# Front phase start-up reworked: sum of squares moved off the tensor engine's per-slab path, first two weight tiles interleaved, and their raw sums evacuated before the RMS scale is known

A Trainium2 kernel in raw Bass, reviewed for correctness before it was run.

## The reference

~~~python
import jax, jax.numpy as jnp
from jax import lax
import numpy as np
D_MODEL = 2048
BATCH = 1
SEQ = 1024
DEPTH = 1
DEC_BATCH = 8
DEC_SEQ = 8
PAST_LEN = 8192
PAGE_SIZE = 128
HEAD = 64
D_R = D_MODEL // 2
H_R = D_R // HEAD
R_W = 64
R_A = 64
D_SHIFT = 3 * D_R + R_W + R_A
CHUNK = 128
D_G = D_MODEL // 2
N_GROUPS = 8
GW = D_G // N_GROUPS
N_IN = D_SHIFT + D_R + 3 * D_G + 2 * D_MODEL
RMS_EPS = 1e-6
LN_EPS = 1e-5
GN_EPS = 64e-5
kernel_name = "rwkv7_chunk_sgu_gated_hybrid_step"
def rms_norm(x, g):
    xf = x.astype(jnp.float32)
    y = xf * lax.rsqrt(jnp.mean(xf * xf, axis=-1, keepdims=True) + RMS_EPS)
    return (y * g).astype(x.dtype)
def layer_norm(x, g, b):
    xf = x.astype(jnp.float32)
    mu = jnp.mean(xf, axis=-1, keepdims=True)
    var = jnp.mean(jnp.square(xf - mu), axis=-1, keepdims=True)
    return ((xf - mu) * lax.rsqrt(var + LN_EPS) * g + b).astype(x.dtype)
def wkv7_scan(S0, r, w, k, v, a, b):
    def step(S, inp):
        r_t, w_t, k_t, v_t, a_t, b_t = inp
        Sa = jnp.einsum('bhvk,bhk->bhv', S, a_t)
        S = S * w_t[:, :, None, :] + Sa[..., None] * b_t[:, :, None, :] + v_t[..., None] * k_t[:, :, None, :]
        y = jnp.einsum('bhvk,bhk->bhv', S, r_t)
        return S, y
    xs = tuple(jnp.swapaxes(t, 0, 1) for t in (r, w, k, v, a, b))
    S, ys = lax.scan(step, S0, xs)
    return S, jnp.swapaxes(ys, 0, 1)
def chunk_spatial_mix(vn, sgu_w, sgu_b):
    Bn, T, _ = vn.shape
    L = CHUNK if T % CHUNK == 0 else T
    C = T // L
    vr = vn.reshape(Bn, C, L, N_GROUPS, GW)
    mask = jnp.tril(jnp.ones((L, L), vn.dtype))
    Wm = sgu_w[:, :L, :L] * mask
    s = jnp.einsum('gts,bcsgd->bctgd', Wm, vr) + jnp.transpose(sgu_b[:, :L])[None, None, :, :, None]
    return s.reshape(Bn, T, D_G)
def mixer_layer(h, shift_prev, S0, norm_g, w_in, shift_mu, w0, w2, a0, a2, k_k, k_a, r_k,
                lnx_g, lnx_b, sgu_ln_g, sgu_ln_b, sgu_w, sgu_b, w_proj_a, w_proj_b, w_out):
    Bn, T, _ = h.shape
    xn = rms_norm(h, norm_g)
    z = xn @ w_in
    zs = z[..., :D_SHIFT]
    zs_prev = jnp.concatenate([shift_prev.astype(z.dtype), zs[:, :-1]], axis=1)
    zs_mix = zs + (zs_prev - zs) * shift_mu
    new_shift = zs[:, -1:]
    r, k, v, wd, ad = jnp.split(zs_mix, [D_R, 2 * D_R, 3 * D_R, 3 * D_R + R_W], axis=-1)
    g_r, u, vg, g_g, gate_a, gate_b = jnp.split(
        z[..., D_SHIFT:], [D_R, D_R + D_G, D_R + 2 * D_G, D_R + 3 * D_G, D_R + 3 * D_G + D_MODEL], axis=-1)
    f32 = jnp.float32
    r, k, v, wd, ad = (t.astype(f32) for t in (r, k, v, wd, ad))
    w_log = -jax.nn.softplus(-(w0 + jnp.tanh(wd) @ w2)) - 0.5
    decay = jnp.exp(-jnp.exp(w_log))
    a_gate = jax.nn.sigmoid(a0 + ad @ a2)
    kk = (k * k_k).reshape(Bn, T, H_R, HEAD)
    kk = kk / jnp.maximum(jnp.linalg.norm(kk, axis=-1, keepdims=True), 1e-12)
    k = k * (1.0 + (a_gate - 1.0) * k_a)
    hs = lambda t: t.reshape(Bn, T, H_R, HEAD)
    rh, kh, vh, ah = hs(r), hs(k), hs(v), hs(a_gate)
    S, y = wkv7_scan(S0.astype(f32), rh, hs(decay), kh, vh, -kk, kk * ah)
    mu = jnp.mean(y, axis=-1, keepdims=True)
    var = jnp.mean(jnp.square(y - mu), axis=-1, keepdims=True)
    y = (y - mu) * lax.rsqrt(var + GN_EPS) * lnx_g.reshape(H_R, HEAD) + lnx_b.reshape(H_R, HEAD)
    y = y + jnp.sum(rh * kh * r_k, axis=-1, keepdims=True) * vh
    y = y.reshape(Bn, T, D_R).astype(h.dtype)
    ya = (y * jax.nn.silu(g_r)) @ w_proj_a
    vn = layer_norm(vg, sgu_ln_g, sgu_ln_b)
    s = chunk_spatial_mix(vn, sgu_w, sgu_b)
    yb = (u * s * jax.nn.silu(g_g)) @ w_proj_b
    m = jax.nn.sigmoid(gate_a) * ya + jax.nn.sigmoid(gate_b) * yb
    return h + m @ w_out, new_shift, S, vn
def setup_inputs(seed: int = 0) -> dict:
    key = jax.random.key(seed)
    ks = jax.random.split(key, 32)
    nrm = lambda k, shape, s: jax.random.normal(k, shape, jnp.float32) * s
    return {
        "x_prompt": nrm(ks[0], (BATCH, SEQ, D_MODEL), 1.0),
        "x_sample": nrm(ks[1], (DEC_BATCH, DEC_SEQ, D_MODEL), 1.0),
        "state_wkv": nrm(ks[2], (DEPTH, DEC_BATCH, H_R, HEAD, HEAD), 0.3),
        "state_shift": nrm(ks[3], (DEPTH, DEC_BATCH, 1, D_SHIFT), 1.0),
        "norm_g": 1.0 + nrm(ks[4], (DEPTH, D_MODEL), 0.05),
        "w_in": nrm(ks[5], (DEPTH, D_MODEL, N_IN), D_MODEL ** -0.5),
        "shift_mu": jax.random.uniform(ks[6], (DEPTH, D_SHIFT), jnp.float32, 0.1, 0.9),
        "w0": nrm(ks[7], (DEPTH, D_R), 0.5),
        "w2": nrm(ks[8], (DEPTH, R_W, D_R), 0.5 * R_W ** -0.5),
        "a0": nrm(ks[9], (DEPTH, D_R), 0.1),
        "a2": nrm(ks[10], (DEPTH, R_A, D_R), R_A ** -0.5),
        "k_k": 0.85 + nrm(ks[11], (DEPTH, D_R), 0.05),
        "k_a": 1.0 + nrm(ks[12], (DEPTH, D_R), 0.05),
        "r_k": nrm(ks[13], (DEPTH, H_R, HEAD), 0.1),
        "lnx_g": 1.0 + nrm(ks[14], (DEPTH, D_R), 0.05),
        "lnx_b": nrm(ks[15], (DEPTH, D_R), 0.02),
        "sgu_ln_g": 1.0 + nrm(ks[16], (DEPTH, D_G), 0.05),
        "sgu_ln_b": nrm(ks[17], (DEPTH, D_G), 0.02),
        "sgu_w": nrm(ks[18], (DEPTH, N_GROUPS, CHUNK, CHUNK), CHUNK ** -0.5),
        "sgu_b": 1.0 + nrm(ks[19], (DEPTH, N_GROUPS, CHUNK), 0.1),
        "w_proj_a": nrm(ks[20], (DEPTH, D_R, D_MODEL), D_R ** -0.5),
        "w_proj_b": nrm(ks[21], (DEPTH, D_G, D_MODEL), D_G ** -0.5),
        "w_out": nrm(ks[22], (DEPTH, D_MODEL, D_MODEL), D_MODEL ** -0.5),
        "final_norm_g": 1.0 + nrm(ks[23], (D_MODEL,), 0.05),
    }
def reference(x_prompt, x_sample, state_wkv, state_shift, norm_g, w_in, shift_mu, w0, w2, a0, a2,
              k_k, k_a, r_k, lnx_g, lnx_b, sgu_ln_g, sgu_ln_b, sgu_w, sgu_b, w_proj_a, w_proj_b,
              w_out, final_norm_g):
    hp, hs = x_prompt, x_sample
    wkv_p, shift_p, wkv_s, shift_s, chunk_v_s = [], [], [], [], []
    shift0 = jnp.zeros((BATCH, 1, D_SHIFT), x_prompt.dtype)
    S0 = jnp.zeros((BATCH, H_R, HEAD, HEAD), jnp.float32)
    for l in range(DEPTH):
        lp = (norm_g[l], w_in[l], shift_mu[l], w0[l], w2[l], a0[l], a2[l], k_k[l], k_a[l], r_k[l],
              lnx_g[l], lnx_b[l], sgu_ln_g[l], sgu_ln_b[l], sgu_w[l], sgu_b[l],
              w_proj_a[l], w_proj_b[l], w_out[l])
        hp, sh_p, S_p, _ = mixer_layer(hp, shift0, S0, *lp)
        hs, sh_s, S_s, vn_s = mixer_layer(hs, state_shift[l], state_wkv[l], *lp)
        wkv_p.append(S_p)
        shift_p.append(sh_p)
        wkv_s.append(S_s.astype(state_wkv.dtype))
        shift_s.append(sh_s.astype(state_shift.dtype))
        chunk_v_s.append(vn_s)
    y_prompt = rms_norm(hp, final_norm_g)
    y_sample = rms_norm(hs, final_norm_g)
    return (y_prompt, y_sample, jnp.stack(wkv_p), jnp.stack(shift_p), jnp.stack(wkv_s),
            jnp.stack(shift_s), jnp.stack(chunk_v_s))
_drawn_inputs = setup_inputs
def setup_inputs(seed=0):
    import zlib
    import numpy as np
    out = dict(_drawn_inputs(seed))
    spreads = {}
    factors = {'k_k': 4.522, 'lnx_g': 3.905, 'lnx_b': 8.0, 'sgu_ln_b': 2.882}
    for name, (base, spread) in spreads.items():
        noise = np.random.default_rng([zlib.crc32(name.encode()), seed]).standard_normal(out[name].shape)
        drawn = base * np.exp(spread * noise) if base else spread * noise
        out[name] = __import__('jax').numpy.asarray(drawn.astype(out[name].dtype))
    for name, factor in factors.items():
        out[name] = (out[name] * factor).astype(out[name].dtype)
    return out
~~~

## The kernel before

This version passed the check below.

Parts that the change does not touch are left out, as marked.

~~~python
from contextlib import ExitStack
import concourse.bass as bass
from concourse import mybir
P = 128
D_MODEL, D_R, D_G = 2048, 1024, 1024
KT = D_MODEL // P
KH = D_R // P
HEAD = 64
PAIRS = D_R // P
PROMPT, BATCH, STEPS = 1024, 8, 8
SAMPLE = BATCH * STEPS
TOK = PROMPT + SAMPLE
NCH = 364
TP = 3 * NCH
ZO = 4
ZW = ZO + TP
PAD = TP - TOK
CH = 64
NCHUNK = PROMPT // CH
Q = 128
T_R, T_K, T_V, T_LR, T_GR = 0, 8, 16, 24, 25
T_U, T_VG, T_GG, T_GA, T_GB, NTILE = 33, 41, 49, 57, 73, 89
N_SHIFT = 25
BASE = 16
LEVELS = (16, 32)
RMS_EPS, LN_EPS, GN_EPS = 1e-6, 1e-5, 64e-5
DECAY = 0.6065306597126334
F32, F32R = mybir.dt.float32, mybir.dt.float32r
ALU, ACT = mybir.AluOpType, mybir.ActivationFunctionType
MUL, ADD, SUB = ALU.mult, ALU.add, ALU.subtract
HP = PAIRS // 2
NHALF = 2
NSTEP = NHALF * (NCHUNK + 1)
NFRONT = T_U
NH = 2 * HP
TABLES = {"ident": P, "avg": P, "ones": P, "mask": 3 * CH, "sample_mask": 3 * CH, "hsum": HP * NH,
# ... lines 37 to 70 left out
class Scope:
# ... lines 72 to 74 left out
    def sb(self, name, shape, dt=F32):
        return self.stack.enter_context(self.nc.sbuf_tensor(name, shape, dt))
    def ps(self, name, shape):
        return self.stack.enter_context(self.nc.psum_tensor(name, shape, F32))
    def sem(self, name):
        self.sems.append(self.nc.alloc_semaphore(name))
        return self.sems[-1]
    def clear(self):
        self.nc.clear_and_free_semaphores(self.sems)
        self.nc.all_engine_barrier()
def pieces(ap):
    return ap.rearrange("p (c n) -> p c n", c=3)
class Gemm:
    def __init__(self, nc, sc, tag, wt, kts, xh, xl, koff):
        self.nc, self.wt, self.kts, self.xh, self.xl, self.koff = nc, wt, kts, xh, xl, koff
        self.raw = [sc.sb(f"{tag}_raw{s}", [P, kts * P]) for s in range(2)]
        self.wh = [sc.sb(f"{tag}_wh{s}", [P, kts * P], F32R) for s in range(2)]
        self.wl = [sc.sb(f"{tag}_wl{s}", [P, kts * P], F32R) for s in range(2)]
        self.acc = [sc.ps(f"{tag}_acc{s}", [P, 3, 512]) for s in range(2)]
        self.w_loaded = [sc.sem(f"{tag}_w_loaded{s}") for s in range(2)]
        self.hi_ready = [sc.sem(f"{tag}_hi_ready{s}") for s in range(2)]
        self.lo_ready = [sc.sem(f"{tag}_lo_ready{s}") for s in range(2)]
        self.group_done = [sc.sem(f"{tag}_group_done{s}") for s in range(2)]
        self.evacuated = [sc.sem(f"{tag}_evacuated{s}") for s in range(2)]
        self.x_ready = sc.sem(f"{tag}_x_ready")
    def load(self, sp, g, i, s):
        sp.wait_ge(self.lo_ready[s], i)
        sp.dma_start(self.raw[s][:, :], tile_of(self.wt, g)).then_inc(self.w_loaded[s], 16)
    def split(self, dve, i, s):
        dve.wait_ge(self.w_loaded[s], i * 16 + 16)
        dve.wait_ge(self.group_done[s], i)
        dve.tensor_copy(self.wh[s][:, :], self.raw[s][:, :]).then_inc(self.hi_ready[s], 1)
        dve.wait_ge(self.hi_ready[s], i + 1)
        dve.tensor_tensor(self.wl[s][:, :], self.raw[s][:, :], self.wh[s][:, :].bitcast(F32),
                          SUB).then_inc(self.lo_ready[s], 1)
    def products(self, pe, i, s, before=lambda k: None):
        pe.wait_ge(self.lo_ready[s], i + 1)
        pe.wait_ge(self.evacuated[s], i)
        for k in range(self.kts):
            before(k)
            kx = k + self.koff[s]
            pe.wait_ge(self.x_ready, kx + 1)
            for w, x in ((self.wh, self.xh), (self.wh, self.xl), (self.wl, self.xh)):
                for c in range(3):
                    mm = pe.matmul(self.acc[s][:, c, 0:NCH], w[s][:, k * P:(k + 1) * P],
                                   x[:, kx, c * NCH:(c + 1) * NCH],
                                   start=(k == 0 and w is self.wh and x is self.xh),
                                   stop=(k == self.kts - 1 and w is self.wl))
        mm.then_inc(self.group_done[s], 1)
    def sums(self, s):
        return self.acc[s][:, :, 0:NCH]
def phase_front(nc, xT, norm_g, wt, mu, shiftT, z, rstd_dram, shift_out):
    with ExitStack() as stack:
        sc = Scope(nc, stack)
        xh = sc.sb("fr_xh", [P, KT, TP], F32R)
        xl = sc.sb("fr_xl", [P, KT, TP], F32R)
        gm = Gemm(nc, sc, "fr", wt, KT, xh, xl, (0, 0))
        stage = [sc.sb(f"fr_stage{s}", [P, ZW]) for s in range(2)]
        sqb = [b[:, ZO:ZW] for b in stage]
        g_sb = sc.sb("fr_g", [P, KT])
        eps = sc.sb("fr_eps", [P, 1])
        ones = sc.sb("fr_ones", [P, P])
        rstd = sc.sb("fr_rstd", [P, TP])
        aux = sc.sb("fr_aux", [P, TP])
        mu_sb, zprev = sc.sb("fr_mu", [P, N_SHIFT]), sc.sb("fr_zprev", [P, N_SHIFT, BATCH])
        sh_out = sc.sb("fr_sh_out", [P, N_SHIFT, 1 + BATCH])
        ring = [aux[:, :], rstd[:, :], gm.raw[1][:, 0:TP]]
        R = len(ring)
        x_loaded = [sc.sem(f"fr_x_loaded{n}") for n in range(R)]
        g_loaded, const_ready = sc.sem("fr_g_loaded"), sc.sem("fr_const_ready")
        sq_ready, sq_summed = sc.sem("fr_sq_ready"), sc.sem("fr_sq_summed")
        rt_ready, rstd_ready, xh_ready = sc.sem("fr_rt_ready"), sc.sem("fr_rstd_ready"), sc.sem("fr_xh_ready")
        stored = [sc.sem(f"fr_stored{s}") for s in range(2)]
        sh_ready, diff_ready, gs_ready = sc.sem("fr_sh_ready"), sc.sem("fr_diff_ready"), sc.sem("fr_gs_ready")
        out_ready, extra_stored = sc.sem("fr_out_ready"), sc.sem("fr_extra_stored")
        mu_loaded = sc.sem("fr_mu_loaded")
        x = lambda n: ring[n % R]
        last_col = slice(ZO + PROMPT - 1, ZO + PROMPT + SAMPLE, STEPS)
        first_of_seq = lambda at: slice(at + PROMPT, at + PROMPT + SAMPLE, STEPS)
        with nc.Block() as block:
            @block.sync
            def _(sp):
                sp.dma_start(g_sb[:, :], norm_g).then_inc(g_loaded, 16)
                gm.load(sp, 0, 0, 0)
                for n in range(KT):
                    if n >= R:
                        sp.wait_ge(gm.x_ready, n - R + 1)
                        sp.wait_ge(sq_ready, n - R + 1)
                    sp.dma_start(x(n)[:, 0:TOK], xT[n]).then_inc(x_loaded[n % R], 16)
                sp.dma_start(mu_sb[:, :], mu).then_inc(mu_loaded, 16)
                sp.dma_start(zprev[:, :, :], shiftT).then_inc(mu_loaded, 16)
                sp.wait_ge(gm.x_ready, KT)
                sp.wait_ge(sq_ready, KT)
                for g in range(1, NFRONT):
                    gm.load(sp, g, g // 2, g % 2)
                sp.wait_ge(rstd_ready, 1)
                sp.dma_start(rstd_dram, rstd[:, :]).then_inc(extra_stored, 16)
                sp.wait_ge(sh_ready, N_SHIFT)
                sp.dma_start(shift_out, sh_out[:, :, :]).then_inc(extra_stored, 16)
                sp.wait_ge(extra_stored, 32)
            @block.gpsimd
            def _(pool):
                pool.memset(ones[:, :], 1.0 / D_MODEL).then_inc(const_ready, 1)
                pool.memset(eps[:, :], RMS_EPS).then_inc(const_ready, 1)
                pool.memset(stage[0][:, 0:ZO], 0.0).then_inc(const_ready, 1)
                pool.memset(stage[1][:, 0:ZO], 0.0).then_inc(const_ready, 1)
                for b in ring:
                    pool.memset(b[:, TOK:TP], 0.0).then_inc(const_ready, 1)
            @block.scalar
            def _(act):
                act.wait_ge(const_ready, 4 + R)
                for n in range(KT):
                    act.wait_ge(x_loaded[n % R], 16 * (n // R + 1))
                    if n >= 2:
                        act.wait_ge(sq_summed, n - 1)
                    nc.scalar.activation(sqb[n % 2], x(n), ACT.Square).then_inc(sq_ready, 1)
                act.wait_ge(sq_summed, KT)
                act.wait_ge(gm.x_ready, KT)
                nc.scalar.activation(pieces(rstd[:, :]), gm.sums(1), ACT.Sqrt, bias=eps[:, 0:1]).then_inc(rt_ready, 1)
                for g in range(NFRONT):
                    i, s = g // 2, g % 2
                    if g >= T_GR:
                        act.wait_ge(gm.evacuated[s], i + 1)
                        after(act, out_ready, g)
                        nc.scalar.activation(aux[:, :], stage[s][:, ZO:ZW], ACT.Sigmoid).then_inc(gs_ready, 1)
                    act.wait_ge(out_ready, g + 1)
                    act.dma_start(z[g], stage[s][:, :]).then_inc(stored[s], 16)
                for s in range(2):
                    act.wait_ge(stored[s], 16 * ((NFRONT + 1 - s) // 2))
            @block.vector
            def _(dve):
                gm.split(dve, 0, 0)
                dve.wait_ge(const_ready, 4 + R)
                dve.wait_ge(g_loaded, 16)
                for n in range(KT):
                    dve.wait_ge(x_loaded[n % R], 16 * (n // R + 1))
                    dve.tensor_scalar(xh[:, n, :], x(n), g_sb[:, n:n + 1], None, MUL).then_inc(xh_ready, 1)
                    dve.wait_ge(xh_ready, n + 1)
                    dve.scalar_tensor_tensor(xl[:, n, :], x(n), g_sb[:, n:n + 1], xh[:, n, :].bitcast(F32), MUL,
                                             SUB).then_inc(gm.x_ready, 1)
                gm.split(dve, 0, 1)
                dve.wait_ge(rt_ready, 1)
                dve.reciprocal(rstd[:, :], rstd[:, :]).then_inc(rstd_ready, 1)
                dve.wait_ge(rstd_ready, 1)
                dve.wait_ge(mu_loaded, 32)
                def evacuate(g, i, s):
                    zs = stage[s][:, ZO:ZW]
                    dve.wait_ge(gm.group_done[s], i + 1)
                    after(dve, stored[s], i * 16)
                    dve.tensor_tensor(pieces(zs), gm.sums(s), pieces(rstd[:, :]), MUL).then_inc(gm.evacuated[s], 1)
                    dve.wait_ge(gm.evacuated[s], i + 1)
                    if g < N_SHIFT:
                        dve.tensor_copy(sh_out[:, g, :], stage[s][:, last_col]).then_inc(sh_ready, 1)
                        dve.tensor_tensor(aux[:, :], stage[s][:, ZO - 1:ZW - 1], zs, SUB).then_inc(diff_ready, 1)
                        dve.wait_ge(diff_ready, 2 * g + 1)
                        dve.tensor_tensor(aux[:, first_of_seq(0)], zprev[:, g, :], stage[s][:, first_of_seq(ZO)],
                                          SUB).then_inc(diff_ready, 1)
                        dve.wait_ge(diff_ready, 2 * g + 2)
                        dve.wait_ge(sh_ready, g + 1)
                        dve.scalar_tensor_tensor(zs, aux[:, :], mu_sb[:, g:g + 1], zs, MUL, ADD).then_inc(out_ready, 1)
                    else:
                        dve.wait_ge(gs_ready, g - T_GR + 1)
                        dve.tensor_tensor(zs, zs, aux[:, :], MUL).then_inc(out_ready, 1)
                for g in range(NFRONT):
                    evacuate(g, g // 2, g % 2)
                    if g + 2 < NFRONT:
                        gm.split(dve, g // 2 + 1, g % 2)
            @block.tensor
            def _(pe):
                pe.wait_ge(const_ready, 1)
                def sum_squares(n):
                    pe.wait_ge(sq_ready, n + 1)
                    for c in range(3):
                        mm = pe.matmul(gm.acc[1][:, c, 0:NCH], ones[:, :], sqb[n % 2][:, c * NCH:(c + 1) * NCH],
                                       start=(n == 0), stop=(n == KT - 1))
                    mm.then_inc(sq_summed, 1)
                gm.products(pe, 0, 0, sum_squares)
                pe.wait_ge(rt_ready, 1)
                for g in range(1, NFRONT):
                    gm.products(pe, g // 2, g % 2)
class Stream:
    PIECES = ((0, 364), (364, 364), (728, 360))
    W = 364
    def __init__(self, nc, sc, xT, wt, z, tiles, slots):
        W, sem = self.W, sc.sem
        self.nc, self.xT, self.wt, self.z, self.tiles = nc, xT, wt, z, tiles
        self.nt = len(tiles)
        self.units = self.nt * len(self.PIECES)
        self.slots = slots
        two = lambda name, shape, dt=F32: [sc.sb(f"{name}{s}", shape, dt) for s in range(2)]
        self.xh, self.xl = sc.sb("st_xh", [P, KT, W], F32R), sc.sb("st_xl", [P, KT, W], F32R)
        self.raw = two("st_raw", [P, KT * P])
        self.wh, self.wl = two("st_wh", [P, KT * P], F32R), two("st_wl", [P, KT * P], F32R)
        self.ring = [sc.sb(f"st_ring{n}", [P, W]) for n in range(4)]
        self.stage = two("st_stage", [P, W])
        self.rstd, self.g_sb = sc.sb("st_rstd", [P, TP]), sc.sb("st_g", [P, KT])
        self.acc = [sc.ps(f"st_acc{s}", [P, 512]) for s in range(2)]
        self.w_loaded = [sem(f"st_w_loaded{s}") for s in range(2)]
        self.x_loaded = [sem(f"st_x_loaded{n}") for n in range(4)]
        self.stored = [sem(f"st_stored{s}") for s in range(2)]
        self.g_loaded, self.rstd_loaded = sem("st_g_loaded"), sem("st_rstd_loaded")
        self.hi_ready, self.lo_ready, self.group_done = sem("st_hi_ready"), sem("st_lo_ready"), sem("st_group_done")
        self.evacuated, self.xh_ready, self.x_ready = sem("st_evacuated"), sem("st_xh_ready"), sem("st_x_ready")
        self.x_used = sem("st_x_used")
        self.gate = sc.sb("st_gate", [P, W])
        self.sig_ready, self.gate_ready, self.gated = sem("st_sig_ready"), sem("st_gate_ready"), sem("st_gated")
    def kind(self, u):
        tile = self.tiles[u % self.nt]
        return "silu" if T_GG <= tile < T_GA else "gated" if T_U <= tile < T_VG else "plain"
    def pairs(self, u):
        return sum(self.kind(v) == "gated" for v in range(u))
    def stores(self, u):
        return sum(self.kind(v) != "silu" for v in range(u % 2, u, 2))
    def upto(self, j):
        return self.units * KT * (j + 1) // self.slots
    def steps(self, j):
        return range(self.upto(j - 1) if j else 0, self.upto(j))
    def width(self, u):
        return slice(0, self.PIECES[u // self.nt][1])
    def cols(self, q, at=0):
        return slice(at + self.PIECES[q][0], at + self.PIECES[q][0] + self.PIECES[q][1])
    def renews(self, u):
        return u % self.nt == self.nt - 1 and u // self.nt + 1 < len(self.PIECES)
    def load_weights(self, sp, u):
        if u < self.units:
            after(sp, self.lo_ready, u - 1)
            sp.dma_start(self.raw[u % 2][:, :], self.wt[self.tiles[u % self.nt]]).then_inc(self.w_loaded[u % 2], 16)
    def load_x(self, sp, q, k):
        n = q * KT + k
        after(sp, self.x_ready, n - 3)
        sp.dma_start(self.ring[k % 4][:, 0:self.PIECES[q][1]], self.xT[k, :, self.cols(q)]
                     ).then_inc(self.x_loaded[k % 4], 16)
    def store(self, sp, u):
        if self.kind(u) == "silu":
            return
        sp.wait_ge(self.evacuated, u + 1)
        if self.kind(u) == "gated":
            sp.wait_ge(self.gated, self.pairs(u) + 1)
        first = ZO + self.PIECES[u // self.nt][0]
        sp.dma_start(self.z[self.tiles[u % self.nt], :, first:first + self.W], self.stage[u % 2][:, :]
                     ).then_inc(self.stored[u % 2], 16)
    def sync_start(self, sp, norm_g, rstd_dram, first_of_recurrence):
        self.load_weights(sp, 0)
        sp.dma_start(self.g_sb[:, :], norm_g).then_inc(self.g_loaded, 16)
        for k in range(4):
            self.load_x(sp, 0, k)
# ... lines 321 to 323 left out
        self.load_weights(sp, 1)
        sp.dma_start(self.rstd[:, :], rstd_dram).then_inc(self.rstd_loaded, 16)
        self.load_weights(sp, 2)
        self.load_weights(sp, 3)
# ... lines 328 to 338 left out
    def sync_end(self, sp):
        for s in range(2):
            sp.wait_ge(self.stored[s], 16 * self.stores(self.units + (self.units - s) % 2))
    def x_high(self, act, q, k):
        n, w = q * KT + k, slice(0, self.PIECES[q][1])
        act.wait_ge(self.x_loaded[k % 4], 16 * (n // 4 + 1))
        if q:
            act.wait_ge(self.x_used, (q - 1) * KT + k + 1)
        self.nc.scalar.activation(self.xh[:, k, w], self.ring[k % 4][:, w], ACT.Copy,
                                  scale=self.g_sb[:, k:k + 1]).then_inc(self.xh_ready, 1)
    def high(self, act, u):
        if u < self.units:
            act.wait_ge(self.w_loaded[u % 2], 16 * (u // 2 + 1))
            after(act, self.group_done, u - 1)
            self.nc.scalar.activation(self.wh[u % 2][:, :], self.raw[u % 2][:, :], ACT.Copy).then_inc(self.hi_ready, 1)
    def sigmoid(self, act, u):
        w, n = self.width(u), self.pairs(u)
        act.wait_ge(self.evacuated, u + 1)
        after(act, self.gated, n)
        self.nc.scalar.activation(self.gate[:, w], self.stage[u % 2][:, w], ACT.Sigmoid).then_inc(self.sig_ready, 1)
    def scalar_start(self, act):
        act.wait_ge(self.g_loaded, 16)
        for k in range(KT):
            self.x_high(act, 0, k)
# ... lines 363 to 374 left out
    def x_low(self, dve, q, k):
        w = slice(0, self.PIECES[q][1])
        dve.wait_ge(self.xh_ready, q * KT + k + 1)
        if q and k == KT - 1:
            dve.wait_ge(self.group_done, q * self.nt)
        dve.scalar_tensor_tensor(self.xl[:, k, w], self.ring[k % 4][:, w], self.g_sb[:, k:k + 1],
                                 self.xh[:, k, w].bitcast(F32), MUL, SUB).then_inc(self.x_ready, 1)
    def low(self, dve, u):
        if u < self.units:
            dve.wait_ge(self.hi_ready, u + 1)
            dve.tensor_tensor(self.wl[u % 2][:, :], self.raw[u % 2][:, :], self.wh[u % 2][:, :].bitcast(F32),
                              SUB).then_inc(self.lo_ready, 1)
    def evacuate(self, dve, u):
        w = self.width(u)
        dve.wait_ge(self.group_done, u + 1)
        after(dve, self.stored[u % 2], 16 * self.stores(u))
        dve.tensor_tensor(self.stage[u % 2][:, w], self.acc[u % 2][:, w], self.rstd[:, self.cols(u // self.nt)],
                          MUL).then_inc(self.evacuated, 1)
    def apply_gate(self, dve, u):
        w, n = self.width(u), self.pairs(u)
        gate, out = self.gate[:, w], self.stage[u % 2][:, w]
        dve.wait_ge(self.sig_ready, n + 1)
        dve.tensor_tensor(gate, gate, self.stage[(u - 1) % 2][:, w], MUL).then_inc(self.gate_ready, 1)
        dve.wait_ge(self.gate_ready, n + 1)
        dve.wait_ge(self.evacuated, u + 1)
        dve.tensor_tensor(out, out, gate, MUL).then_inc(self.gated, 1)
    def vector_start(self, dve):
        dve.wait_ge(self.g_loaded, 16)
        for k in range(KT):
            self.x_low(dve, 0, k)
# ... lines 405 to 418 left out
    def tensor_slot(self, pe, j):
        for t in self.steps(j):
            u, k = t // KT, t % KT
            q, s, w = u // self.nt, u % 2, self.width(u)
            if k == 0:
                pe.wait_ge(self.lo_ready, u + 1)
                after(pe, self.evacuated, u - 1)
            if u % self.nt == 0:
                pe.wait_ge(self.x_ready, q * KT + k + 1)
            for wt, x in ((self.wh, self.xh), (self.wl, self.xh), (self.wh, self.xl)):
                mm = pe.matmul(self.acc[s][:, w], wt[s][:, k * P:(k + 1) * P], x[:, k, w],
# ... lines 430 to 432 left out
            if k == KT - 1:
                mm.then_inc(self.group_done, 1)
            elif self.renews(u):
                mm.then_inc(self.x_used, 1)
def phase_mix(nc, a, z, rstd_dram, inv_a, inv_t, yT):
    with ExitStack() as stack:
        sc = Scope(nc, stack)
        sb, sem = sc.sb, sc.sem
        K = 5
        J = CH // BASE
        LANES = 2 * HP * J
        FIRST, LAST = -1, NSTEP + 1
# ... lines 445 to 461 left out
        A_AT, R_AT = (1, 0), (0, 1)
# ... lines 463 to 488 left out
        EE, LL, BB = (E0, E1), (L0, L1), (B0, B1)
        LO, HI = slice(0, HP * CH), slice(HP * CH, 2 * HP * CH)
# ... lines 491 to 516 left out
        NL = len(LEVELS)
# ... lines 518 to 538 left out
        def s_load(sp, i):
# ... lines 540 to 546 left out
            sp.dma_start(v_pad[s][:, :, CH:2 * CH], z[T_V + f:T_V + f + HP, :, tokens(i, ZO)].rearrange("n p c -> p n c")
                         ).then_inc(z_loaded[s], 16)
            sp.dma_start(zlr[s][:, :], z[T_LR, :, tokens(i, ZO)]).then_inc(z_loaded[s], 16)
        def s_gate(sp, i):
            f = HP * half(i)
# ... lines 552 to 587 left out
        def v_bias(dve, e):
            for j in range(2):
                dve.wait_ge(wa_done, 2 * e + j + 1)
                dve.tensor_tensor(swa[:, j, :, :], quarter((E0, L0)[j], LO),
                                  lrb[:, j, pairs(e)].unsqueeze(2).broadcast_to([P, HP, CH]), ADD).then_inc(wab_ready, 1)
        def a_sigmoids(act, e):
            act.wait_ge(wab_ready, 2 * e + 2)
            nc.scalar.activation(swa[:, :, :, :], swa[:, :, :, :], ACT.Sigmoid).then_inc(sig_ready, 1)
        def v_scan(dve, e):
            dve.wait_ge(sig_ready, e + 1)
            dve.tensor_tensor_scan(flat(cum[:, :, :]), resets[is_sample(e)], flat(sw), 0.0, MUL, ADD).then_inc(cum_ready, 1)
        def v_k(dve, e):
            have_z(dve, e)
            after(dve, k_ready, e)
            dve.scalar_tensor_tensor(k2[:, :, :], sa, -1.0, par(1, e), ADD, MUL).then_inc(t1_ready, 1)
            dve.wait_ge(t1_ready, e + 1)
            dve.scalar_tensor_tensor(k2[:, :, :], k2[:, :, :], 1.0, k_of(e), ADD, MUL).then_inc(k2_ready, 1)
        def p_kk(pool, e):
            have_z(pool, e)
# ... lines 607 to 609 left out
        def p_cum1(pool, e):
            pool.wait_ge(cum_ready, e + 1)
            pool.tensor_tensor(sw, cum[:, :, :], sw, SUB).then_inc(cum1_ready, 1)
        def p_rk(pool, e):
            pool.wait_ge(k2_ready, e + 1)
# ... lines 615 to 622 left out
        def a_exps(act, e):
            act.wait_ge(cum_ready, e + 1)
            after(act, bkw_ready, 2 * e)
            after(act, wc_ready, e)
            nc.scalar.activation(ep[:, :, :], cum[:, :, :], ACT.Exp, scale=-DECAY).then_inc(exp_ready, 1)
            nc.scalar.activation(en[:, :, :], cum[:, :, :], ACT.Exp, scale=DECAY).then_inc(exp_ready, 1)
        def a_before(act, e):
            act.wait_ge(cum1_ready, e + 1)
            nc.scalar.activation(em[:, :, :], sw, ACT.Exp, scale=-DECAY).then_inc(exp_ready, 1)
        def a_square(act, e):
            act.wait_ge(kkr_ready, e + 1)
            nc.scalar.activation(sq[:, :, :], kk[:, :, :], ACT.Square).then_inc(sq_ready, 1)
        def t_sumsq(pe, e):
            pe.wait_ge(sq_ready, e + 1)
            pe.wait_ge(wab_ready, 2 * e + 2)
            pe.matmul(bank[L0][:, LO], ones[:, :], flat(sq[:, :, :]), start=True, stop=True).then_inc(ss_done, 1)
        def a_norm(act, e):
            act.wait_ge(ss_done, e + 1)
            after(act, kk_ready, e)
            nc.scalar.activation(rn[:, :, :], quarter(L0, LO), ACT.Sqrt).then_inc(nrm_ready, 1)
        def p_clamp(pool, e):
            pool.wait_ge(nrm_ready, e + 1)
# ... lines 645 to 648 left out
        def t_bonus(pe, e):
            pe.wait_ge(rkp_ready, e + 1)
            pe.wait_ge(wab_ready, 2 * e + 2)
            pe.matmul(bank[E0][:, LO], ones[:, :], flat(rk[:, :, :]), start=True, stop=True).then_inc(bonus_done, 1)
        def v_kk(dve, e):
            dve.wait_ge(rn_ready, e + 1)
# ... lines 655 to 679 left out
        def a_values(act, c):
            act.wait_ge(vt_done, c + 1)
            after(act, s_done, states_at(c - 1))
            nc.scalar.activation(pb(zz, c)[:, :, :], by4(E0), ACT.Copy).then_inc(zv_ready, 1)
        def t_m(pe, c):
            pe.wait_ge(b_ready, c + 1)
# ... lines 686 to 703 left out
        def v_at(dve, c):
# ... lines 705 to 707 left out
            for h in range(2):
                dve.tensor_tensor(pb(at, c)[H2[h], :, :], pb(m, c)[H2[0], :, h, A_AT[h], :], eye, ADD).then_inc(at_ready, 1)
        def v_wc(dve, c):
            src = ep[:, :, :].rearrange("p u (b t) -> p u b t", t=STEPS)[:, :, :, STEPS - 1]
# ... lines 712 to 725 left out
        def p_bonus(pool, c):
            pool.wait_ge(bv_ready, c + 1)
            after(pool, yv_ready, c - 1)
            pool.tensor_tensor(pb(bonus, c)[:, :, :], bv[:, :, :], par(4, c), ADD).then_inc(bonus_ready, 1)
        def t_bkt(pe, c):
            pe.wait_ge(bkw_ready, 2 * c + 2)
# ... lines 732 to 737 left out
        def a_bkt(act, c):
            act.wait_ge(bkt_done, c + 1)
            nc.scalar.activation(pb(bkt, c)[:, :, :], by4(L1), ACT.Copy).then_inc(bkt_ready, 1)
        def s_blocks(sp, c):
            heads = inv_a.rearrange("(u h j) e -> h u (j e)", h=2, j=J)
# ... lines 743 to 751 left out
        def p_inverse(pool, c):
            pool.wait_ge(at_taken, 16 * (c + 1))
            N = BASE - 2
            for j in range(1, BASE - 1):
# ... lines 756 to 761 left out
                pool.tensor_tensor(grown[:, 0:j, j + 1:BASE], grown[:, 0:j, j + 1:BASE], outer[:, 0:j, j + 1:BASE],
                                   ADD).then_inc(step_ready, 1)
            pool.wait_ge(step_ready, (c + 1) * N)
            pool.tensor_copy(upper, grown.rearrange("x i j -> x j i")).then_inc(upper_ready, 1)
# ... lines 766 to 823 left out
        def v_grow(dve, c, n):
# ... lines 825 to 828 left out
            if n < levels(c) - 1:
                dst = split_at(t[:, :, :], b, 0)
                dve.wait_ge(lt_done, 2 * (grown_at(c) + n + 1))
                dve.tensor_tensor(dst, dst, compact(E1, 1, b), ADD).then_inc(lt_ready, 1)
            dst = split_at(pb(tt, c)[:, :, :], b, 1)
            dve.tensor_tensor(dst, dst, compact(E1, 2, b), ADD).then_inc(ltt_ready, 1)
        def t_sample(pe, d):
            pe.wait_ge(sts_loaded, 16 * (d - S0 + 1))
# ... lines 837 to 849 left out
        def a_sample(act, d):
            for h in range(2):
                act.wait_ge(xr_done, 2 * (d - S0) + h + 1)
                for j, at_j in ((0, A_AT[h]), (1, R_AT[h])):
                    nc.scalar.activation(xr[H2[h], :, j, :], by4(LL[h])[H2[h], :, at_j * CH:(at_j + 1) * CH],
                                         ACT.Copy).then_inc(xr_ready, 1)
        def t_rhs(pe, d):
            pe.wait_ge(zv_ready, d + 1)
# ... lines 858 to 877 left out
        def a_rhs(act, d):
            for h in range(2):
                act.wait_ge(x_done, 2 * d + h + 1)
                nc.scalar.activation(xst[H2[h], :, :], quarter(BB[h], LO)[H2[h], :, :], ACT.Copy).then_inc(x_ready, 1)
        def t_u(pe, d):
            pe.wait_ge(x_ready, 2 * d + 2)
            pe.wait_ge(ltt_ready, level_at(d + 1))
            pe.wait_ge(t_loaded, 64 * (d + 1))
# ... lines 886 to 891 left out
        def a_u(act, d):
            for h in range(2):
                act.wait_ge(u_done, 2 * d + h + 1)
                nc.scalar.activation(pb(zz, d)[H2[0], :, H2[h]], quarter(BB[h], LO)[H2[0], :, :], ACT.Copy).then_inc(u_ready, 1)
        def t_y(pe, d):
            pe.wait_ge(u_ready, 2 * d + 2)
# ... lines 898 to 905 left out
        def a_zmask(act, d, b):
            act.wait_ge(u_ready, 2 * d + 2)
            after(act, s_done, states_at(d) + b - 1)
            nc.scalar.activation(zmask[b % 2][:, :, :], pb(zz, d)[:, :, :], ACT.Copy,
                                 scale=rmask[:, b:b + 1]).then_inc(zmask_ready, 1)
        def t_state(pe, d, b):
            values = pb(zz, d)
# ... lines 913 to 933 left out
        def v_state(dve, d, b):
# ... lines 935 to 937 left out
            dve.wait_ge(s_done, n + 1)
            dve.tensor_tensor(state_of(d, b), stw[:, :, :], quarter(B0, LO), ADD).then_inc(st_ready, 1)
        def a_y(act, d):
            act.wait_ge(y_done, d + 1)
            after(act, yo_ready, d)
            nc.scalar.activation(y[:, :, :], quarter(B1, LO), ACT.Copy).then_inc(y_ready, 1)
        def v_sample_y(dve, d):
            dve.wait_ge(y_done, d + 1)
            dve.wait_ge(yo_ready, d)
            dve.tensor_tensor(y[:, :, :], quarter(B1, LO), xr[:, :, 1, :], ADD).then_inc(y_ready, 1)
        def t_mean(pe, d):
            pe.wait_ge(y_ready, d + 1)
            pe.wait_ge(st_ready, states_at(d + 1))
            pe.matmul(bank[B0][:, HI], avg[:, :], flat(y[:, :, :]), start=True, stop=True).then_inc(mean_done, 1)
        def v_center(dve, d):
            dve.wait_ge(mean_done, d + 1)
            dve.tensor_tensor(y[:, :, :], y[:, :, :], quarter(B0, HI), SUB).then_inc(yc_ready, 1)
        def a_ysq(act, d):
            act.wait_ge(yc_ready, d + 1)
            nc.scalar.activation(ysq[:, :, :], y[:, :, :], ACT.Square).then_inc(ysq_ready, 1)
        def t_var(pe, d):
            pe.wait_ge(ysq_ready, d + 1)
            pe.matmul(bank[B1][:, HI], avg[:, :], flat(ysq[:, :, :]), start=True, stop=True).then_inc(var_done, 1)
        def a_sd(act, d):
            act.wait_ge(var_done, d + 1)
            after(act, yn_ready, d)
            nc.scalar.activation(rs[:, :, :], quarter(B1, HI), ACT.Sqrt, bias=eps[:, 0:1]).then_inc(sd_ready, 1)
        def v_rs(dve, d):
            dve.wait_ge(sd_ready, d + 1)
# ... lines 967 to 970 left out
        def p_out(pool, d):
# ... lines 972 to 974 left out
            pool.wait_ge(bonus_ready, d + 1)
            pool.tensor_tensor(y[:, :, :], y[:, :, :], pb(bonus, d)[:, :, :], ADD).then_inc(yv_ready, 1)
            pool.wait_ge(yv_ready, d + 1)
            pool.wait_ge(gate_loaded[d % 2], 16 * (d // 2 + 1))
# ... lines 979 to 1154 left out
        with nc.Block() as block:
            @block.sync
            def _(sp):
                def first_load(sp):
                    sp.wait_ge(filled, 1 + len(pool_fills))
                    s_load(sp, 0)
                gm.sync_start(sp, a["norm_g"], rstd_dram, first_load)
# ... lines 1162 to 1174 left out
            def _(pool):
                pool.memset(eps[:, :], GN_EPS).then_inc(filled, 1)
                for b in pool_fills:
                    pool.memset(full(b), 0.0).then_inc(filled, 1)
# ... lines 1179 to 1181 left out
            def _(act):
# ... lines 1183 to 1185 left out
                gm.scalar_start(act)
                act.wait_ge(filled, 1 + len(pool_fills))
                act.wait_ge(par_loaded, 64)
                all_slots(act, scalar_slot, gm.scalar_slot)
            @block.vector
            def _(dve):
                for b in dve_fills:
                    dve.memset(full(b), 0.0).then_inc(dve_filled, 1)
                dve.wait_ge(dve_filled, len(dve_fills))
                gm.vector_start(dve)
                dve.wait_ge(filled, 1 + len(pool_fills))
                dve.wait_ge(par_loaded, 64)
                all_slots(dve, vector_slot, gm.vector_slot)
            @block.tensor
            def _(pe):
                pe.wait_ge(par_loaded, 64)
                pe.wait_ge(filled, 1 + len(pool_fills))
                pe.wait_ge(dve_filled, len(dve_fills))
                all_slots(pe, tensor_slot, gm.tensor_slot)
def phase_sgu(nc, z, wT, bias, ln_par, sT, vn_out):
    with ExitStack() as stack:
        sc = Scope(nc, stack)
        sb, sem = sc.sb, sc.sem
        G, W = PAIRS, 384
        PIECES = ((0, 384), (384, 384), (768, 320))
        NP = len(PIECES)
# ... lines 1212 to 1234 left out
        LAST, TAIL = NP - 1, slice(2 * Q, 2 * Q + SAMPLE)
        with nc.Block() as block:
            @block.sync
            def _(sp):
# ... lines 1239 to 1250 left out
                def store(q):
                    for n in range(G):
                        i = q * G + n
                        sp.wait_ge(out_ready, i + 1)
                        sp.dma_start(sT[n, :, span(q)], so[i % 4][:, w(q)]).then_inc(stored[i % 4], 16)
                load_v(0)
                load_v(1)
# ... lines 1258 to 1266 left out
                for j in range(4):
                    sp.wait_ge(stored[j], NP * G // 4 * 16)
                sp.wait_ge(vn_stored, 16)
            @block.gpsimd
# ... lines 1271 to 1436 left out
class Tail:
    PIECES = ((0, 384), (384, 384), (768, 320))
    W = 384
# ... lines 1440 to 1468 left out
def phase_tail(nc, z, yT, sT, w_proj, xT, w_out, final_g, outT):
    with ExitStack() as stack:
        tl = Tail(nc, Scope(nc, stack))
        PIECES, NP, NU = tl.PIECES, len(tl.PIECES), 2 * KT * len(tl.PIECES)
# ... lines 1473 to 1698 left out
OUTPUTS = {
# ... lines 1700 to 1702 left out
def program(nc, a):
    scratch = lambda name, shape: nc.dram_tensor(name, shape, F32, kind="Internal").ap()
# ... lines 1705 to 1739 left out
def kernel(**inputs):
# ... lines 1741 to 1745 left out
    aps = {n[3:]: nc.dram_tensor(n, a.shape, mybir.dt.from_np(a.dtype), kind="ExternalInput").ap()
           for n, a in arrays.items()}
    for n, shape in OUTPUTS.items():
        aps[n] = nc.dram_tensor(n, shape, F32, kind="ExternalOutput").ap()
# ... lines 1750 to 1762 left out
~~~

## The change

The start of the front phase is reorganised so the tensor engine can start on two weight tiles while x is still arriving. The scalar engine forms the high part of x and of the first two weight tiles, and squares each x slab in place. The vector engine forms the low parts and adds the squares into one buffer, so only three short matmuls against `ones` are needed for the mean. The unscaled products of tiles 0 and 1 are copied out by the scalar engine and multiplied by `rstd` later, which frees their PSUM banks early.

~~~diff
--- before.py
+++ after.py
@@ -120,8 +120,18 @@
                                    x[:, kx, c * NCH:(c + 1) * NCH],
                                    start=(k == 0 and w is self.wh and x is self.xh),
                                    stop=(k == self.kts - 1 and w is self.wl))
         mm.then_inc(self.group_done[s], 1)
+    def step(self, pe, s, k):
+        if k == 0:
+            pe.wait_ge(self.lo_ready[s], 1)
+        pe.wait_ge(self.x_ready, k + 1)
+        for w, x in ((self.wh, self.xh), (self.wh, self.xl), (self.wl, self.xh)):
+            for c in range(3):
+                mm = pe.matmul(self.acc[s][:, c, 0:NCH], w[s][:, k * P:(k + 1) * P], x[:, k, c * NCH:(c + 1) * NCH],
+                               start=(k == 0 and w is self.wh and x is self.xh), stop=(k == self.kts - 1 and w is self.wl))
+        if k == self.kts - 1:
+            mm.then_inc(self.group_done[s], 1)
     def sums(self, s):
         return self.acc[s][:, :, 0:NCH]
 def phase_front(nc, xT, norm_g, wt, mu, shiftT, z, rstd_dram, shift_out):
     with ExitStack() as stack:
@@ -129,21 +139,25 @@
         xh = sc.sb("fr_xh", [P, KT, TP], F32R)
         xl = sc.sb("fr_xl", [P, KT, TP], F32R)
         gm = Gemm(nc, sc, "fr", wt, KT, xh, xl, (0, 0))
         stage = [sc.sb(f"fr_stage{s}", [P, ZW]) for s in range(2)]
-        sqb = [b[:, ZO:ZW] for b in stage]
+        ssq = stage[1][:, ZO:ZW]
         g_sb = sc.sb("fr_g", [P, KT])
         eps = sc.sb("fr_eps", [P, 1])
         ones = sc.sb("fr_ones", [P, P])
         rstd = sc.sb("fr_rstd", [P, TP])
         aux = sc.sb("fr_aux", [P, TP])
         mu_sb, zprev = sc.sb("fr_mu", [P, N_SHIFT]), sc.sb("fr_zprev", [P, N_SHIFT, BATCH])
         sh_out = sc.sb("fr_sh_out", [P, N_SHIFT, 1 + BATCH])
-        ring = [aux[:, :], rstd[:, :], gm.raw[1][:, 0:TP]]
+        ring = [aux[:, :], rstd[:, :], stage[0][:, ZO:ZW]]
         R = len(ring)
         x_loaded = [sc.sem(f"fr_x_loaded{n}") for n in range(R)]
         g_loaded, const_ready = sc.sem("fr_g_loaded"), sc.sem("fr_const_ready")
-        sq_ready, sq_summed = sc.sem("fr_sq_ready"), sc.sem("fr_sq_summed")
+        sq_ready, sq_added, sq_summed = sc.sem("fr_sq_ready"), sc.sem("fr_sq_added"), sc.sem("fr_sq_summed")
+        scaled = sc.sem("fr_scaled")
+        ms = [sc.ps(f"fr_ms{j}", [P, 512]) for j in range(2)]
+        SUMS = ((0, slice(0, 512)), (1, slice(512, 1024)), (0, slice(1024, TP)))
+        LAG = 4
         rt_ready, rstd_ready, xh_ready = sc.sem("fr_rt_ready"), sc.sem("fr_rstd_ready"), sc.sem("fr_xh_ready")
         stored = [sc.sem(f"fr_stored{s}") for s in range(2)]
         sh_ready, diff_ready, gs_ready = sc.sem("fr_sh_ready"), sc.sem("fr_diff_ready"), sc.sem("fr_gs_ready")
         out_ready, extra_stored = sc.sem("fr_out_ready"), sc.sem("fr_extra_stored")
@@ -154,19 +168,17 @@
         with nc.Block() as block:
             @block.sync
             def _(sp):
                 sp.dma_start(g_sb[:, :], norm_g).then_inc(g_loaded, 16)
-                gm.load(sp, 0, 0, 0)
                 for n in range(KT):
                     if n >= R:
-                        sp.wait_ge(gm.x_ready, n - R + 1)
-                        sp.wait_ge(sq_ready, n - R + 1)
+                        sp.wait_ge(sq_added, n - R + 1)
+                    if n in (1, 3):
+                        gm.load(sp, n // 2, 0, n // 2)
                     sp.dma_start(x(n)[:, 0:TOK], xT[n]).then_inc(x_loaded[n % R], 16)
                 sp.dma_start(mu_sb[:, :], mu).then_inc(mu_loaded, 16)
                 sp.dma_start(zprev[:, :, :], shiftT).then_inc(mu_loaded, 16)
-                sp.wait_ge(gm.x_ready, KT)
-                sp.wait_ge(sq_ready, KT)
-                for g in range(1, NFRONT):
+                for g in range(2, NFRONT):
                     gm.load(sp, g, g // 2, g % 2)
                 sp.wait_ge(rstd_ready, 1)
                 sp.dma_start(rstd_dram, rstd[:, :]).then_inc(extra_stored, 16)
                 sp.wait_ge(sh_ready, N_SHIFT)
@@ -182,16 +194,31 @@
                     pool.memset(b[:, TOK:TP], 0.0).then_inc(const_ready, 1)
             @block.scalar
             def _(act):
                 act.wait_ge(const_ready, 4 + R)
+                def square(n):
+                    act.wait_ge(gm.x_ready, n + 1)
+                    nc.scalar.activation(x(n), x(n), ACT.Square).then_inc(sq_ready, 1)
+                act.wait_ge(g_loaded, 16)
                 for n in range(KT):
                     act.wait_ge(x_loaded[n % R], 16 * (n // R + 1))
-                    if n >= 2:
-                        act.wait_ge(sq_summed, n - 1)
-                    nc.scalar.activation(sqb[n % 2], x(n), ACT.Square).then_inc(sq_ready, 1)
-                act.wait_ge(sq_summed, KT)
-                act.wait_ge(gm.x_ready, KT)
-                nc.scalar.activation(pieces(rstd[:, :]), gm.sums(1), ACT.Sqrt, bias=eps[:, 0:1]).then_inc(rt_ready, 1)
+                    nc.scalar.activation(xh[:, n, :], x(n), ACT.Copy, scale=g_sb[:, n:n + 1]).then_inc(xh_ready, 1)
+                    if n % 3 == 0 and n < 6:
+                        s = n // 3
+                        act.wait_ge(gm.w_loaded[s], 16)
+                        nc.scalar.activation(gm.wh[s][:, :], gm.raw[s][:, :], ACT.Copy).then_inc(gm.hi_ready[s], 1)
+                    if n:
+                        square(n - 1)
+                square(KT - 1)
+                def raw_sums(s):
+                    act.wait_ge(gm.group_done[s], 1)
+                    nc.scalar.activation(pieces(stage[s][:, ZO:ZW]), gm.sums(s), ACT.Copy).then_inc(gm.evacuated[s], 1)
+                act.wait_ge(sq_added, KT)
+                raw_sums(0)
+                for n, (j, c) in enumerate(SUMS):
+                    act.wait_ge(sq_summed, n + 1)
+                    nc.scalar.activation(rstd[:, c], ms[j][:, 0:c.stop - c.start], ACT.Sqrt, bias=eps[:, 0:1]).then_inc(rt_ready, 1)
+                raw_sums(1)
                 for g in range(NFRONT):
                     i, s = g // 2, g % 2
                     if g >= T_GR:
                         act.wait_ge(gm.evacuated[s], i + 1)
@@ -202,28 +229,45 @@
                 for s in range(2):
                     act.wait_ge(stored[s], 16 * ((NFRONT + 1 - s) // 2))
             @block.vector
             def _(dve):
-                gm.split(dve, 0, 0)
                 dve.wait_ge(const_ready, 4 + R)
                 dve.wait_ge(g_loaded, 16)
+                def add(n):
+                    dve.wait_ge(sq_ready, n + 1)
+                    if n == 0:
+                        dve.tensor_copy(ssq, x(n)).then_inc(sq_added, 1)
+                    else:
+                        dve.wait_ge(sq_added, n)
+                        dve.tensor_tensor(ssq, ssq, x(n), ADD).then_inc(sq_added, 1)
                 for n in range(KT):
-                    dve.wait_ge(x_loaded[n % R], 16 * (n // R + 1))
-                    dve.tensor_scalar(xh[:, n, :], x(n), g_sb[:, n:n + 1], None, MUL).then_inc(xh_ready, 1)
                     dve.wait_ge(xh_ready, n + 1)
                     dve.scalar_tensor_tensor(xl[:, n, :], x(n), g_sb[:, n:n + 1], xh[:, n, :].bitcast(F32), MUL,
                                              SUB).then_inc(gm.x_ready, 1)
-                gm.split(dve, 0, 1)
-                dve.wait_ge(rt_ready, 1)
+                    if n % 3 == 0 and n < 6:
+                        s = n // 3
+                        dve.wait_ge(gm.hi_ready[s], 1)
+                        dve.tensor_tensor(gm.wl[s][:, :], gm.raw[s][:, :], gm.wh[s][:, :].bitcast(F32),
+                                          SUB).then_inc(gm.lo_ready[s], 1)
+                    if n:
+                        add(n - 1)
+                add(KT - 1)
+                gm.split(dve, 1, 0)
+                dve.wait_ge(rt_ready, len(SUMS))
                 dve.reciprocal(rstd[:, :], rstd[:, :]).then_inc(rstd_ready, 1)
                 dve.wait_ge(rstd_ready, 1)
                 dve.wait_ge(mu_loaded, 32)
                 def evacuate(g, i, s):
                     zs = stage[s][:, ZO:ZW]
-                    dve.wait_ge(gm.group_done[s], i + 1)
-                    after(dve, stored[s], i * 16)
-                    dve.tensor_tensor(pieces(zs), gm.sums(s), pieces(rstd[:, :]), MUL).then_inc(gm.evacuated[s], 1)
-                    dve.wait_ge(gm.evacuated[s], i + 1)
+                    if g < 2:
+                        dve.wait_ge(gm.evacuated[s], 1)
+                        dve.tensor_tensor(zs, zs, rstd[:, :], MUL).then_inc(scaled, 1)
+                        dve.wait_ge(scaled, g + 1)
+                    else:
+                        dve.wait_ge(gm.group_done[s], i + 1)
+                        after(dve, stored[s], i * 16)
+                        dve.tensor_tensor(pieces(zs), gm.sums(s), pieces(rstd[:, :]), MUL).then_inc(gm.evacuated[s], 1)
+                        dve.wait_ge(gm.evacuated[s], i + 1)
                     if g < N_SHIFT:
                         dve.tensor_copy(sh_out[:, g, :], stage[s][:, last_col]).then_inc(sh_ready, 1)
                         dve.tensor_tensor(aux[:, :], stage[s][:, ZO - 1:ZW - 1], zs, SUB).then_inc(diff_ready, 1)
                         dve.wait_ge(diff_ready, 2 * g + 1)
@@ -236,22 +280,27 @@
                         dve.wait_ge(gs_ready, g - T_GR + 1)
                         dve.tensor_tensor(zs, zs, aux[:, :], MUL).then_inc(out_ready, 1)
                 for g in range(NFRONT):
                     evacuate(g, g // 2, g % 2)
-                    if g + 2 < NFRONT:
+                    if 0 < g and g + 2 < NFRONT:
                         gm.split(dve, g // 2 + 1, g % 2)
             @block.tensor
             def _(pe):
                 pe.wait_ge(const_ready, 1)
-                def sum_squares(n):
-                    pe.wait_ge(sq_ready, n + 1)
-                    for c in range(3):
-                        mm = pe.matmul(gm.acc[1][:, c, 0:NCH], ones[:, :], sqb[n % 2][:, c * NCH:(c + 1) * NCH],
-                                       start=(n == 0), stop=(n == KT - 1))
-                    mm.then_inc(sq_summed, 1)
-                gm.products(pe, 0, 0, sum_squares)
-                pe.wait_ge(rt_ready, 1)
-                for g in range(1, NFRONT):
+                def sum_squares():
+                    pe.wait_ge(sq_added, KT)
+                    for n, (j, c) in enumerate(SUMS):
+                        if n == 2:
+                            pe.wait_ge(rt_ready, 1)
+                        pe.matmul(ms[j][:, 0:c.stop - c.start], ones[:, :], ssq[:, c], start=True, stop=True).then_inc(sq_summed, 1)
+                for k in range(KT + LAG):
+                    if k < KT:
+                        gm.step(pe, 0, k)
+                    if k >= LAG:
+                        gm.step(pe, 1, k - LAG)
+                    if k == KT + LAG - 3:
+                        sum_squares()
+                for g in range(2, NFRONT):
                     gm.products(pe, g // 2, g % 2)
 class Stream:
     PIECES = ((0, 364), (364, 364), (728, 360))
     W = 364
~~~

## The check

The check is the build for the chip, then a run in the instruction-level simulator with its race detector on. The run must end, and the outputs must be finite and agree with the reference within bounds. The ways it can end:

A. it passes
B. a data race: two accesses to the same memory (SBUF, PSUM or DRAM) that nothing orders, a PSUM bank conflict among them
C. a semaphore race: a wait that different increments can meet, or an increment or clear that is not ordered with a wait and can change what the wait sees
D. deadlock or hang: instructions wait on each other for ever, whether the build finds the cycle, the simulator stops, or the run times out
E. NaN or inf turns up in an output or on the way
F. wrong values: finite, but they differ from the reference by more than the check allows
G. a read of memory that was never written or still holds another tile's data, or an access out of bounds
H. the build refuses the kernel: no space, an operand or instruction that the hardware rules do not allow, or a check of the builder such as low-precision accumulation
I. the chip stops the program with an error

## The review, before the run

**PSUM space.** Each `acc` is [P, 3, 512] fp32, three banks, so the pair takes six. `ms` adds two single banks, making eight of eight. SBUF does not grow, because `ssq` and the third ring slot are views of `stage`.

**Ring of x slabs (`aux`, `rstd`, `stage[0][:, ZO:ZW]`).**
- A slab is loaded, read by ACT for `xh`, read by DVE for `xl`, squared in place by ACT, then read by DVE in `add`.
- The chain is `x_loaded`, `xh_ready`, `gm.x_ready`, `sq_ready`, `sq_added`, and each link is waited on.
- Reload of slab n waits `sp.wait_ge(sq_added, n - R + 1)`, so the last reader of slab n-3 is finished.
- The pad columns TOK:TP are zeroed in all three slots and stay zero when squared. ACT and DVE both wait for `const_ready` 4 + R = 7.

**Deadlock in the load loop.**
- SP at n needs add(n-3), which DVE runs in iteration n-2. That needs slab n-2, already issued.
- At n = 3, SP needs add(0), which needs square(0) in ACT iteration 1.
- ACT iteration 0 waits for `w_loaded[0]`, issued at n = 1 with no wait. ACT iteration 3 waits for `w_loaded[1]`, issued just before slab 3. No cycle.

**`ssq` in `stage[1]`.** Adds are ordered by `dve.wait_ge(sq_added, n)`. PE waits for 16. ACT overwrites it in `raw_sums(1)` only after `sq_summed` 3 and `group_done[1]`. Columns 0:ZO, the zero shift column, are never touched.

**`stage[0]` and `rstd` reuse.** Both are overwritten after `act.wait_ge(sq_added, KT)`, when all slabs are consumed. DVE reaches `aux` only after `rt_ready` 3.

**`ms` banks.** Widths are 512, 512 and 68, together 1092. The third sum reuses `ms[0]` behind `pe.wait_ge(rt_ready, 1)`, which ACT raises after reading the first. ACT may then read `ms[1]` while PE writes `ms[0]`, a different bank. The PSUM page of the Trainium skill limits the bit-clearing of a starting matmul to its own bank, so the open group in `acc[1]` survives.

**PE and ACT waiting on each other.** `sum_squares` runs at k = 17, after step(0, 15) has raised `group_done[0]` at k = 15. ACT therefore passes `raw_sums(0)`, takes `sq_summed` 1 and raises `rt_ready`. Steps (1, 14) and (1, 15) follow, and `raw_sums(1)` comes after all three square roots.

**Counters with two writers.** This area deserves the least trust.
- `hi_ready[s]`: ACT raises it to 1, and DVE waits for that before its own later increments. `split(dve, 1, 0)` waits for 2.
- `evacuated[s]`: ACT raises it to 1. DVE waits for 1, and its next increment needs `group_done[s]` 2, which needs PE past its wait for 1.
- `y_ready` in the mix phase already has two incrementing engines.

**Weights.** Tiles 0 and 1 load with i = 0 and tile 2 waits `lo_ready[0]` 1. `w_loaded[0]` reaches 32 for `split(1, 0)`. That split also waits `group_done[0]` 1 before rewriting `wh[0]`. The guard `0 < g and g + 2 < NFRONT` covers tiles 3 to 32, and tile 2 is split earlier, so none is missed or repeated. DVE reads `raw` after `hi_ready`, which follows the DMA through ACT.

**Steps.** `step` starts each bank at k = 0 on the wh·xh product and stops on wl at k = 15. The two tiles use separate banks.

**Scale of tiles 0 and 1.** DVE multiplies after `evacuated[s]` and `rstd_ready`, then waits on `scaled` g + 1 before reading the result. Later tiles keep the old path.

**Numerics.** The low part is taken against the rounded high part, so the engine that rounds does not matter. `Stream` already uses ACT Copy with a pointer scale into fp32r. The mean factor is still 1/D_MODEL in `ones`, and pads give 1/sqrt(eps) = 1000 times zero.

**Chances:** A 93%, B 2%, C 1%, D 1%, E 0.5%, F 1%, G 0.5%, H 1%, I 0%.

Forecast: A.

## The result

The version passed the check. It also gave the right result on a Trainium2 chip.

## Which parts matter

Each of these was run through the same check:

- the change without its part at lines 215 to 225 (from `gm.split(dve, 0, 1)`) of the kernel before: deadlocked ("DeadlockException: Deadlock detected! / simulate(): machine quiescent with 29 timeline(s) still parked — deadlock: /   core 0 I-181: parked on SemWait { wait: SyncWait { sync_type: semaphore, id: 111, ant_name: Some("fr_x_loaded0"), wait_mode: sem_ge_imm, wait_value: Some(32), wait_reg: None }, receive_overhead_ns: 8 }")

## Why

The pass rests on a few orderings. One is tested by the shown run; the rest follow from the code and were not run separately.

**The slab ring and the vector engine's adds.** A slab goes through `x_loaded`, `xh_ready`, `gm.x_ready`, `sq_ready` and `sq_added`, and its slot is reloaded only behind `sp.wait_ge(sq_added, n - R + 1)`.

The run that keeps lines 215 to 225 as they were before tests the last link. Without the new part the vector engine's x loop contains no call to `add`, so `sq_added` stays at 0. In code order:
- SP at n = 3 stands at `sp.wait_ge(sq_added, n - R + 1)`, value 1, before its load of weight tile 1 and its DMA of slab 3.
- ACT at n = 3 stands at its first line, a wait for `x_loaded[0]` to reach 16 * (3 // 3 + 1) = 32. Slab 3's DMA is what would raise it.
- DVE at n = 3 waits for `xh_ready` 4, which ACT has not raised.

ACT waits for SP, and SP waits for an increment that no engine issues any more. The message names `fr_x_loaded0` with value 32. In this version only ACT waits on that semaphore. Had the reload waited for `n - R` instead, the DMA could overwrite a slab that `add` still reads (not run).

**The final sums.** Three matmuls share two banks, and the third writes `ms[0]` again. `pe.wait_ge(rt_ready, 1)` holds it until ACT has taken the first square root from that bank. Without the wait, PE could write columns that ACT is still reading (not run). ACT reaches that square root because `step(0, 15)` raised `group_done[0]` at k = 15, while `sum_squares` comes at k = 17.

**Reuse of `stage[1]`.** It holds `ssq` until ACT writes raw sums there. All three waits on `sq_summed` stand before `raw_sums(1)`, so PE has finished reading. Calling `raw_sums(1)` before them would deadlock: it waits for `group_done[1]`, which PE raises after `sum_squares`, and `sum_squares` waits for the `rt_ready` that ACT raises after its first square root (not run).

**The vector engine between its adds and `rt_ready`.** `gm.split(dve, 1, 0)` waits for `group_done[0]` 1 and `w_loaded[0]` 32. All 16 adds and both `lo_ready` increments come before it, so PE and SP can supply both. Placed ahead of `add(KT - 1)` it would not by itself close a cycle, because `group_done[0]` does not depend on that add.

**Counters.** ACT gives `evacuated[s]` its first increment. DVE's first increment there needs `group_done[s]` 2, and PE reaches that only past its own wait for `evacuated[s]` 1. The guard `0 < g` keeps tile 2 from being split twice, which would put `hi_ready[0]` and `lo_ready[0]` out of step with later waits (not run).

**Values.** `wl` and `xl` are taken against the rounded high parts, whichever engine rounded them. Tiles 0 and 1 are multiplied by `rstd` after `evacuated[s]` and `rstd_ready`.

**Not settled.** The run with the part left out stops at n = 3, so it says nothing of the new branch `if g < 2`, which it also removes. No run shown isolates the `rt_ready` wait, the `0 < g` guard or the `sq_summed` order.

## On a chip

This version also gave the right result on a Trainium2 chip, so nothing is left open for that run. In general, as the Trainium skill's PSUM page states, two engines on one bank and partition quadrant at once end in an error status, mostly with wrong or dropped data. The two `ms` banks, the waits on `sq_summed` and the `rt_ready` wait keep PE and ACT apart there, by the code; no shown run takes one of these waits away by itself.

## The review in hindsight

The forecast was right. The deciding step was working the load loop with numbers: "At n = 3, SP needs add(0), which needs square(0) in ACT iteration 1." The run without the vector engine's part stopped at that trip, with the wait for 32 on `fr_x_loaded0`, because no `add` was left to release SP.

The review also placed `sum_squares` at k = 17, after `group_done[0]` at k = 15. That rules out a mutual wait between PE and ACT over `ms[0]`.

One gap is real but small. The review checked the `split(dve, 1, 0)` counts under weights, but did not walk it as a blocking point that stands before `dve.wait_ge(rt_ready, len(SUMS))`. The code closes it, since every `add` and both low parts of the first two weight tiles come earlier on that engine.

The place it trusted least, the counters with two writers, gave no trouble. No run shown tests it on its own.

## What to carry to other kernels

When a ring's release moves to another semaphore, name the engine that now raises it, and count the first trip that waits on it. Here the adds on the vector engine are what raises `sq_added`, on which the load of slab 3 waits, and the run without them stopped on that slab. When a part-removed run stops early, take it as evidence only for what comes before the stop. For a PSUM bank used twice in a short sequence, find the wait that separates the first read from the second write.
